# A change to a kernel

A Trainium2 kernel in raw Bass. Each change is traced through the code before it is run; then its result is given, and at the end why.

## The inputs

From the reference program:

~~~python
D_MODEL = 1024
BATCH = 1
SEQ = 512
DEPTH = 2
N_MEM = 256
HEAD_DIM = 64
MIX_WIDTH = 3 * D_MODEL // 4
MIX_HEADS = MIX_WIDTH // HEAD_DIM
MEM_HEADS = 4
MEM_WIDTH = MEM_HEADS * HEAD_DIM
NSA_KV_GROUPS = 4
NSA_GROUP_SIZE = MIX_HEADS // NSA_KV_GROUPS
KV_WIDTH = NSA_KV_GROUPS * HEAD_DIM
CMP_BLOCK = 32
CMP_STRIDE = 16
CMP_HIDDEN = 2 * HEAD_DIM
SEL_BLOCK = 64
SEL_TOPN = 16
WINDOW = 512
NSA_Q_BLOCK = 64
FORCE_SCORE = 1.0e4
NSA_IN = MIX_WIDTH + 6 * KV_WIDTH + 3 * MIX_HEADS + MEM_WIDTH
DECAY_LORA = 64
ICLR_LORA = 64
GATE_LORA = 160
RW_SHIFT = 3 * MIX_WIDTH + DECAY_LORA + ICLR_LORA + GATE_LORA
RW_IN = RW_SHIFT + MEM_WIDTH
GN_EPS = 64e-5
FFN_HIDDEN = -(-8 * D_MODEL // (3 * 256)) * 256
N_NSA = (DEPTH + 1) // 2
N_RWKV = DEPTH // 2
RMS_EPS = 1e-6
NEG_INF = -1e30
DEPTH_2 = 1
MEM_LEN = 256
D_MIX = D_MODEL
SSD_DIM = D_MIX // 2
SSD_HEAD_DIM = 64
SSD_HEADS = SSD_DIM // SSD_HEAD_DIM
SSD_GROUPS = 2
SSD_STATE = 64
CONV_K = 4
CHUNK = 128
SB_HEAD_DIM = 64
def setup_inputs(seed=0):
    out = dict(first_inputs(seed))
    for name, value in second_inputs(seed + 1).items():
        if name != "x":
            out[name + "_2"] = value
    return out
def setup_inputs(seed=0):
    import zlib
    import numpy as np
    out = dict(_drawn_inputs(seed))
    spreads = {}
    factors = {'norm_mem': 7.57,
     'rw_w2': 8.0,
     'rw_k_k': 2.924,
     'rw_lnx_b': 5.107,
     'norm_mix_g_2': 2.809,
     'conv_b_2': 4.397,
     'ssd_norm_g_2': 6.049,
     'sb_norm_g_2': 5.12,
     'norm_xa_g_2': 8.0,
     'norm_mem_g_2': 8.0,
     'norm_ff_g_2': 10.319,
     'final_g_2': 8.081}
    for name, (base, spread) in spreads.items():
        noise = np.random.default_rng([zlib.crc32(name.encode()), seed]).standard_normal(out[name].shape)
        drawn = base * np.exp(spread * noise) if base else spread * noise
        out[name] = __import__('jax').numpy.asarray(drawn.astype(out[name].dtype))
    for name, factor in factors.items():
        out[name] = (out[name] * factor).astype(out[name].dtype)
    return out
~~~

## The kernel

This version passes the check below. Parts that the changes do not touch are left out, as marked.

~~~python
import math
from contextlib import ExitStack
import numpy as np
import concourse.bass as bass
from concourse import mybir
F32 = mybir.dt.float32
F16 = mybir.dt.float16
BF16 = mybir.dt.bfloat16
ALU = mybir.AluOpType
ACT = mybir.ActivationFunctionType
AX = mybir.AxisListType
P = 128
D = 1024
KC = D // P
S = 512
TT = S // P
M = 256
HD = 64
# ... lines 19 to 30 left out
CH = 64
NCH = S // CH
JP = H1 // 2
# ... lines 34 to 57 left out
class Steps:
    def __init__(self, sem, *names):
        self.sem, self.names = sem, names
    def at(self, name, rnd):
        return rnd * len(self.names) + self.names.index(name) + 1
# ... lines 63 to 66 left out
def block_stack(nc, a, out, upto=None):
    ctx = ExitStack()
    with ctx:
        def sb(name, shape, dt=F32):
            return ctx.enter_context(nc.sbuf_tensor(name, shape, dt))
        def sem(name):
            return ctx.enter_context(nc.semaphore(name))
# ... lines 74 to 100 left out
        eps = sb("eps", [P, 5])
# ... lines 102 to 108 left out
        small = sb("small", [P, 6, 32])
        gates = small[:, :, :].rearrange("p a b -> p (a b)")[:, 0:TT * 36].rearrange("p (t n) -> p t n", t=TT)
# ... lines 111 to 124 left out
        consts = sem("consts")
        ident_ready = sem("ident_ready")
        vec_in = sem("vec_in")
# ... lines 128 to 147 left out
        normed = sem("normed")
# ... lines 149 to 160 left out
        att_exp = sem("att_exp")
        att_weight = sem("att_weight")
        att_turned = sem("att_turned")
        att_copied = sem("att_copied")
# ... lines 165 to 171 stand in the diff
        rp_sigma = sem("rp_sigma")
        rp_root = sem("rp_root")
        rp_exp = sem("rp_exp")
        rp_max = sem("rp_max")
# ... lines 176 to 189 left out
        gn_lo = sem("gn_lo")
        sd_v = sem("sd_v")
        sd_a = sem("sd_a")
        sc_t = sem("sc_t")
# ... lines 194 to 199 stand in the diff
        sb_logits = sem("sb_logits")
        sb_sums = sem("sb_sums")
        sb_min = sem("sb_min")
        sb_soft = sem("sb_soft")
# ... lines 204 to 217 left out
        def panel(*srcs):
            p = {"slot": len(panels) % NSLOT, "n": len(panels), "until": None}
            before = panels[-NSLOT]["level"] if len(panels) >= NSLOT else 0
            p["parts"] = [(f(wring[:, p["slot"], :]), src) for f, src in srcs]
# ... lines 222 to 231 left out
        def columns(w, c0, n, k=KC):
# ... lines 233 to 239 left out
        vec_dmas = []
        nrow = [0]
        def vrow(name, src, n):
            vec[name] = nrow[0]
            r = 0
            while r < n:
                j, o = divmod(nrow[0] + r, P)
                m = min(n - r, P - o)
                vec_dmas.append((rows[o:o + m, j, :], src[r:r + m, :]))
                r += m
            nrow[0] += n
        for nm in ("norm1", "norm_mem", "norm2"):
            vrow(nm, a[nm].rearrange("l (k p) -> (l k) p", p=P), 2 * KC)
        for nm in ("final_norm", "final_g_2"):
            vrow(nm, a[nm].rearrange("(k p) -> k p", p=P), KC)
        for nm in ("norm_mix_g_2", "norm_xa_g_2", "norm_mem_g_2", "norm_ff_g_2"):
            vrow(nm, a[nm].rearrange("l (k p) -> (l k) p", p=P), KC)
        for nm in ("ssd_norm_g_2", "sb_norm_g_2"):
            vrow(nm, a[nm].rearrange("l (k p) -> (l k) p", p=P), 4)
        vrow("rw_mu", a["rw_mu"][:, 0:20 * P].rearrange("l (k p) -> (l k) p", p=P), 20)
        for nm in ("rw_w0", "rw_a0", "rw_k_k", "rw_k_a", "rw_lnx_w", "rw_lnx_b"):
# ... lines 261 to 291 left out
        mem_panel = rows_panel(a["mem"], 2)
# ... lines 293 to 363 left out
        for c0, dst in ((MIX + 2 * KV, ksT), (MIX + 4 * KV, kwT), (MIX + 6 * KV + 36, qmT)):
# ... lines 365 to 418 left out
        def mem_groups(l, qm, pb, ptb):
            for c in range(2):
                ob = bank[6 + c % 2]
                for i in range(TT):
                    group(pb, ptb, slope=1.0, N=M, gates=None, first=None, ob=(i == 0),
                          units=[dict(q=qm[hf * HD:hf * HD + HD, c, i * P:i * P + P], k=kmT[l][hf * HD:hf * HD + HD, c, :],
                                      D=zeros[:, :], o=ob[hf * HD:hf * HD + HD, i * P:i * P + P], start=True,
# ... lines 426 to 450 left out
        wo_jobs = [None, None]
        wo_jobs[0] = residual(a["w_o"][0], hT, KC)
# ... lines 453 to 464 left out
        ffn = [swiglu(0)]
        rT, kT7, vT7 = blk(0, 6), blk(6, 6), blk(12, 6)
        kkT, bT, bonT = blk(18, 6), blk(24, 6), blk(30, 6)
        lo, lo2, lo3, qm1 = blk(36)[:, 0, :], blk(37)[:, 0, :], blk(38)[:, 0, :], blk(39, 2)
# ... lines 469 to 529 left out
        wo_jobs[1] = residual(a["w_o"][1], hT, KC)
# ... lines 531 to 550 left out
        zT, xbc, q2, k2, v2 = blk(0, 4), blk(4, 6), blk(10, 4), blk(14, 4), blk(18, 4)
# ... lines 552 to 565 left out
        for c0, dst, sc in ((1288, q2, HD ** -0.5), (1800, k2, 1.0)):
# ... lines 567 to 576 left out
        XD, Btok = blk(24, 4), blk(28)[:, 0, :]
        xd_tiles = [tile("v") for _ in range(4)]
# ... lines 579 to 582 left out
        ER = [blk(33)[:, 0, :], blk(34)[:, 0, :]]
        CT = [blk(35)[:, 0, :], blk(50)[:, 0, :]]
        XDD = [blk(22)[:, 0, :], blk(51)[:, 0, :]]
# ... lines 586 to 591 left out
        nsb = norm(yB, (h_hi[:, 4:8, :], h_lo[:, 4:8, :]), ("sb_norm_g_2", 0), 4, S, 1)
        wout_jobs = residual(a["w_out_2"][0], hT, KC)
        n2b = norm(xT, hT, ("norm_xa_g_2", 0), KC, S, 1)
# ... lines 595 to 602 left out
        for h in range(XH):
            ob = bank[6 + h % 2]
            for i2 in range(2):
                group((8, 10, 12, 20), (14, 16, 18), slope=1.0, N=M, gates=None, first=None, ob=(i2 == 0),
                      units=[dict(q=qx[:, h, i * P:i * P + P], k=kxT[:, h, :], D=zeros[:, :], o=ob[:, i * P:i * P + P],
# ... lines 608 to 612 left out
        n2c = norm(xT, hT, ("norm_ff_g_2", 0), KC, S, 1)
# ... lines 614 to 621 left out
        n2f = norm(xT, yT, ("final_g_2", 0), KC, S, 1)
# ... lines 623 to 625 left out
        for halves in (ffn[0][2], ffn[1][2], ff2_halves):
            for hf, ts, ps, h in halves:
                for w, k0, kk in ps:
                    if w is ps[-1][0]:
# ... lines 630 to 633 left out
        def read_out(eng, ts):
            for e, s_ in (("v", evac_v), ("a", evac_a)):
                n = [t.order for t in ts if t.eng == e]
                if n:
                    eng.wait_ge(s_, max(n) + 1)
# ... lines 639 to 648 left out
            def link(ins):
                n[0] += 1
                ins.then_inc(s_, 1)
                eng.wait_ge(s_, n[0])
            return link
        RC_T = Steps(rc_t, "ga", "gk", "tokb", "tokk", "tokv", "eye",
                     *[f"{x}{l}{h}" for l in range(1, 6) for x in "yt" for h in range(2)])
        RC_V = Steps(rc_v, "ga", "gk", "t0", *[f"t{l}{h}" for l in range(1, 6) for h in range(2)])
        RC_A = Steps(rc_a, "tokb", "tokk", "tokv", *[f"y{l}{h}" for l in range(1, 6) for h in range(2)])
# ... lines 658 to 664 stand in the diff
        block = ctx.enter_context(nc.Block())
# ... lines 666 to 671 stand in the diff
                    sp.dma_start(dst, src).then_inc(landed[p["slot"]], 16)
            o = out.rearrange("z (t p) d -> p (z t) d", p=P)
            for tt in range(TT):
                read_out(sp, out_tiles[2 * tt:2 * tt + 2])
                sp.dma_start(o[:, tt, :], out_sb[:, tt, :]).then_inc(out_sent, 16)
            sp.wait_ge(out_sent, 16 * TT)
        @block.gpsimd
        def _(pool):
# ... lines 680 to 693 left out
            for i, e in enumerate((EPS1, EPS2, EPS_GN, 1.0, 1e-24)):
                link(ms(eps[:, i:i + 1], e))
# ... lines 696 to 702 left out
            pool.nop().then_inc(consts, 1)
            link(ms(zeros[:], 0.0))
            link(ms(blockones[:], 0.0))
            for hf in range(2):
                s_ = slice(hf * HD, hf * HD + HD)
# ... lines 708 to 726 left out
            link(nc.gpsimd.iota(distc[:], pattern=[[-P, TT], [CS, NCMP]], base=CB - 1, channel_multiplier=-1,
                                allow_small_or_imprecise_dtypes=True))
            link(aff(out=distc[:], in_=distc[:], compare_op=ALU.is_ge, fill=NEG, base=-(CB - 1),
                     pattern=[[P, TT], [-CS, NCMP]], channel_multiplier=1))
            fill(triu[:], 1.0, ([[1, P]], 0, -1, 0.0))
            link(ms(state[:], 0.0))
            pool.nop().then_inc(consts, 1)
# ... lines 734 to 736 left out
            pool.nop().then_inc(consts, 1)
            for c in range(NCH):
# ... lines 739 to 741 left out
                for l in range(6):
# ... lines 743 to 746 left out
                    nc.gpsimd.tensor_tensor(jn(ALT[:, l % NALT, :]), GA[c % 2][:, :, 0:HD],
                                            level[:, l:l + 1, :].broadcast_to([P, JP, HD]), ALU.mult).then_inc(rc_p, 1)
            pool.wait_ge(rc_p, 6 * NCH)
            fill(triu_s, 1.0, ([[1, P]], -1, -1, 0.0))
            fill(ntril, -1.0, ([[-1, P]], 0, 1, 0.0))
# ... lines 752 to 757 stand in the diff
            seen = set()
            def opened(t):
                if t.n >= NBANK:
                    read_out(pe, [tiles[t.n - NBANK]])
            def arrived(w):
                if w["n"] not in seen:
                    seen.add(w["n"])
# ... lines 765 to 768 left out
            def products(t, sums, nm=None):
                opened(t)
                for v, prods in sums:
                    for i, p in enumerate(prods):
                        if p[2] is not None:
# ... lines 774 to 780 stand in the diff
                opened(t)
                for v, src in views:
                    last = nc.tensor.transpose(v, src, ident[0:src.shape[0], 0:src.shape[0]])
                last.then_inc(acc_full, 1)
            def norm_sum(nm, ks=None):
                for k in (range(nm["k"]) if ks is None else ks):
# ... lines 787 to 789 left out
            def gemm(jobs, nm=None, then=None):
                for n, j in enumerate(jobs):
                    products(j[0], j[1], nm)
                    if then is not None and n:
                        norm_sum(then, [n - 1])
                if then is not None:
                    norm_sum(then, [len(jobs) - 1])
            def split_sum(halves, h0, then):
                for hf, ts, ps, h in halves:
                    for t in ts:
                        opened(t)
                    for w, k0, kk in ps:
# ... lines 802 to 804 left out
                        for c, t in enumerate(ts):
                            for k in range(kk):
                                for i, (a_, b_) in enumerate((("hi", 0), ("hi", 1), ("lo", 0))):
                                    last = mm(bank[t.bank][:], w[a_][:, k, c * P:c * P + P], h[b_][:, k0 + k, :],
                                              start=(k0 + k == 0 and i == 0), stop=(w is ps[-1][0] and k == kk - 1 and i == 2))
                            if w is ps[-1][0]:
                                last.then_inc(acc_full, 1)
                        if w is not ps[-1][0]:
                            last.then_inc(panel_read, 1)
                        if hf == 1 and w is ps[0][0]:
                            norm_sum(then, range(4))
                norm_sum(then, range(4, 8))
# ... lines 817 to 832 left out
                            last = nc.tensor.transpose(bank[4 + w][:, t * P:t * P + P], g["P"][w][:, t * P:t * P + P], ident[:])
# ... lines 834 to 859 left out
            pe.wait_ge(consts, 1)
            pe.wait_ge(vec_in, 16 * len(vec_dmas))
# ... lines 862 to 906 left out
            pe.wait_ge(consts, 2)
# ... lines 908 to 926 left out
            def swiglu_pe(f):
                nm, jobs, halves, h0, then = f
# ... lines 929 to 944 left out
            pe.wait_ge(lora_in, 2)
# ... lines 946 to 965 left out
            pe.wait_ge(rp_done, JP)
# ... lines 967 to 976 left out
            def gram(c, name, src, b0):
                for j in range(JP):
                    for hs in halves2:
                        o = bank[b0 + j // 3][hs, (j % 3) * P:(j % 3) * P + P]
                        cs = slice(c * CH, c * CH + CH)
# ... lines 982 to 984 left out
            def tok(c, src, b_):
                cs = slice(c * CH, c * CH + CH)
                small_mm(b_, lambda hs, j: src[hs, j, cs], lambda hs, j: ident[hs, hs]).then_inc(rc_t, 1)
            for c in range(NCH + 1):
# ... lines 989 to 991 left out
                if d >= 0:
# ... lines 993 to 995 left out
                    for j in range(JP):
# ... lines 997 to 1009 left out
                if d >= 0:
                    pe.wait_ge(rs_a, d + 1)
                    for j in range(JP):
# ... lines 1013 to 1021 left out
                if d >= 0:
                    for j in range(JP):
# ... lines 1024 to 1047 left out
            pe.wait_ge(rs_v, RS_V.at("y", NCH - 1))
            gn_sum = lambda t, v: products(t, [(bank[t.bank][:], [(blockones[:], v, None)])])
            gn_sum(gn_tiles[0]["s"], rT[:, 0, :])
            for j in range(JP):
                if j + 1 < JP:
# ... lines 1053 to 1063 stand in the diff
                turned(t, [(bank[t.bank][:, (2 * kk + tt) * P:(2 * kk + tt) * P + P],
                            mem2_panel["v"][:, tt, (2 * k + kk) * P:(2 * k + kk) * P + P]) for kk in range(2) for tt in range(2)])
            norm_sum(mem2_norm)
            gemm(mem2_jobs, mem2_norm)
            norm_sum(n2a)
            if upto == "b1":
                return
            gemm(z_jobs, n2a)
            gemm(conv_jobs)
            gemm([dt_job])
            gemm(qkv_jobs)
            pe.wait_ge(conv_a, 12)
            for c, t in enumerate(xd_tiles):
                turned(t, [(bank[t.bank][:, k * P:k * P + P], xbc[:, k, c * P:c * P + P]) for k in range(4)])
            turned(bt_tile, [(bank[bt_tile.bank][:, c * P:c * P + P], xbc[:, 4, c * P:c * P + P]) for c in range(4)])
            pe.wait_ge(sd_v, 1)
            opened(ac_tile)
            mm(bank[ac_tile.bank][:, 0:32], triu[:], small[:, 1, :], start=True, stop=True)
            mm(bank[ac_tile.bank][:, 32:64], ones[:], small[:, 1, :], start=True, stop=True).then_inc(acc_full, 1)
            read_out(pe, xd_tiles + [bt_tile])
            pe.wait_ge(sd_v, 2)
            read_out(pe, [ac_tile])
            def ssd_rows(c):
                cs = slice(c * P, c * P + P)
                if c:
                    pe.wait_ge(sc_v, SC_V.at("m", c - 1))
                for h in range(SH):
                    mm(bank[4 + h // 4][:, (h % 4) * P:(h % 4) * P + P],
                       small[:, 1, c * 8 + h:c * 8 + h + 1].broadcast_to([P, P]), triu[:], start=True, stop=True)
                for g in range(SG):
                    gs = slice(g * HD, g * HD + HD)
                    last = mm(bank[(6, 2)[g]][:, 0:P], xbc[gs, 4, cs], xbc[gs, 5, cs], start=True, stop=True)
                last.then_inc(sc_t, 1)
            ssd_rows(0)
# ... lines 1098 to 1104 stand in the diff
                    g = h // 4
                    gs = slice(g * HD, g * HD + HD)
                    o = bank[(7, 1)[g]][(h % 2) * HD:(h % 2) * HD + HD, (h // 2 % 2) * P:(h // 2 % 2) * P + P]
                    last = mm(o, XD[:, c, h * HD:h * HD + HD], MM_[c % 2][g][:, (h % 4) * P:(h % 4) * P + P], start=True, stop=(c == 0))
# ... lines 1109 to 1114 stand in the diff
                last.then_inc(sf_t, 1)
            pe.wait_ge(sf_v, SF_V.at("st", TT - 1))
            norm_sum(nssd)
            read_out(pe, jobs_of(qkv_jobs))
            nu = 4 * SH
            pe.wait_ge(consts, 4)
            pe.wait_ge(rooted, nssd["j"] + 1)
            def logits(u):
                h, js = u // 4, 3 - u % 4
                hs = slice((h % 2) * HD, (h % 2) * HD + HD)
# ... lines 1125 to 1128 left out
            def later(u):
# ... lines 1130 to 1132 left out
                more = dict(start=False, stop=False, skip_group_check=True)
# ... lines 1134 to 1150 left out
                later(u)
                if u % 4 == 0 and u:
                    sb_values(u // 4 - 1)
            sb_values(SH - 1)
# ... lines 1155 to 1162 stand in the diff
            pe.wait_ge(att_out, nout[0])
            gemm(wxo_jobs, then=n2c)
            gemm(ff1_jobs, n2c)
            split_sum(ff2_halves, 2 * FT, n2f)
            pe.wait_ge(scaled, n2f["b"] + KC)
            for i, t in enumerate(out_tiles):
                tt, kh = divmod(i, 2)
                turned(t, [(bank[t.bank][:, k * P:k * P + P], yT[:, kh * 4 + k, tt * P:tt * P + P]) for k in range(4)])
        @block.scalar
# ... lines 1172 to 1180 stand in the diff
                    w = splits[at[0]]
                    act.wait_ge(landed[w["slot"]], w["level"])
                    if at[0] >= NSPLIT:
                        act.wait_ge(*splits[at[0] - NSPLIT]["read"])
                    A(w_hi[:, at[0] % NSPLIT, 0:w["size"]], wring[:, w["slot"], 0:w["size"]], ACT.Copy).then_inc(split_hi, 1)
                    at[0] += 1
            def tile_in(t):
                if t.split is not None:
                    split_to(splits_until(t.split + AHEAD, t.split))
                act.wait_ge(acc_full, t.n + 1)
            def copy_out(t, dst, v, scale=1.0):
                tile_in(t)
                A(dst, v, ACT.Copy if isinstance(scale, float) else ACT.Identity, scale=scale).then_inc(evac_a, 1)
            def norm_root(nm, ready=None):
                n = nm["n"]
                if nm["c"]:
                    act.wait_ge(normed, nm["c"])
                for k in range(nm["k"]):
                    if ready is not None:
# ... lines 1200 to 1202 left out
                    A(ntmp[:, k % 2, 0:n], nm["src"][:, k, 0:n], ACT.Square).then_inc(squared, 1)
# ... lines 1204 to 1206 left out
                link(A(rsb[:, 0:n], bank[4][:, 0:n], ACT.Ln, scale=1.0 / (nm["k"] * P), bias=eps[:, nm["eps"]:nm["eps"] + 1]))
                A(rsb[:, 0:n], rsb[:, 0:n], ACT.Exp, scale=-0.5).then_inc(rooted, 1)
# ... lines 1209 to 1230 left out
            def attention(name):
                g0, g1 = att_stage[name]
                def probs(g):
# ... lines 1234 to 1237 left out
                    for w in range(2):
                        last = A(g["P"][w][:, 0:g["N"]], g["s"][w][:, 0:g["N"]], ACT.Exp, scale=g["slope"],
                                 bias=g["st"][:, 1, w:w + 1], accum_out=g["st"][:, 2, w:w + 1])
# ... lines 1241 to 1262 left out
            def spread(jobs):
                for t, _, dst, v, c in jobs:
                    split_to(splits_until(t.split + AHEAD, t.split))
                    if t.eng == "a":
                        tile_in(t)
                        for g in range(2):
                            gs = slice(g * HD, g * HD + HD)
# ... lines 1270 to 1279 left out
            read_out(act, mem_tiles + x_tiles)
            split_to(splits_until(AHEAD, 0))
            for l in range(2):
                if l:
                    read_out(act, jobs_of(mem_jobs[0]))
# ... lines 1285 to 1289 left out
            for j in range(2):
                act.wait_ge(gelu_in, j + 1)
                A(ctmp[:], ctmp[:], ACT.Exp, scale=-2.0 * math.sqrt(2.0 / math.pi)).then_inc(gelu_exp, 1)
# ... lines 1293 to 1295 left out
            A(gates[:], gates[:], ACT.Exp, scale=-1.0).then_inc(gate_exp, 1)
# ... lines 1297 to 1299 left out
            A(CU[:], CU[:], ACT.Exp).then_inc(cmp_e, 1)
# ... lines 1301 to 1303 left out
            m = wo_jobs[0][0][0].split
# ... lines 1305 to 1309 left out
            def swiglu_act(f, jw):
                nm, jobs, halves, h0, then = f
# ... lines 1312 to 1321 left out
                norm_root(then, added_split(halves))
            if upto == "wo0":
                return
            swiglu_act(ffn[0], wo_jobs[0])
            if upto == "l0":
                return
            for t, _, dst, v, j, m in shift_jobs:
                tile_in(t)
                A(dst, v, ACT.Identity, scale=omu[0:m, j:j + 1]).then_inc(shifted, 1)
            act.wait_ge(evac_v, shift_jobs[-1][0].order + 1)
# ... lines 1332 to 1339 stand in the diff
                if j >= 2:
                    act.wait_ge(rp_done, j - 1)
                A(tmp[j % 2][3], kT7[:, j, :], ACT.Square, scale=col("rw_k_k", j)).then_inc(rp_square, 1)
            def rp_sigmoids(j):
                t, t_ = rp_tiles[j], tmp[j % 2]
                for i, (n, c0) in enumerate((("w", 0), ("a", 6))):
                    tile_in(t[n])
                    A(t_[i], bank[t[n].bank][:], ACT.Exp, scale=-1.0, bias=ncols[:, c0 + j:c0 + j + 1]).then_inc(evac_a, 1)
                act.wait_ge(evac_a, t["a"].order + 1)
                for i in range(2):
                    last = A(t_[i], t_[i], ACT.Ln, bias=eps[:, 3:4])
                link(last)
                for i in range(2):
                    last = A(t_[i], t_[i], ACT.Exp, scale=-1.0)
# ... lines 1354 to 1356 left out
                link(A(t_[2], t_[2], ACT.Ln))
                A(t_[2], t_[2], ACT.Exp, scale=-0.5).then_inc(rp_root, 1)
            rp_squares(0)
            rp_sigmoids(0)
            for j in range(JP):
                t_ = tmp[j % 2]
                if j + 1 < JP:
                    rp_squares(j + 1)
                act.wait_ge(rp_scan, j + 1)
                A(t_[6], t_[5], ACT.Exp, scale=-S0)
                A(t_[5], t_[5], ACT.Exp, scale=S0)
                A(t_[3], t_[0], ACT.Exp, scale=S0).then_inc(rp_exp, 1)
                if j + 1 < JP:
# ... lines 1370 to 1372 left out
            m = wo_jobs[1][0][0].split
# ... lines 1374 to 1395 left out
            for j in range(JP):
                if j + 1 < JP:
# ... lines 1398 to 1400 left out
                A(gtmp[j][1], bank[t.bank][:], ACT.Ln, scale=1.0 / HD, bias=eps[:, 2:3]).then_inc(evac_a, 1)
                act.wait_ge(evac_a, t.order + 1)
                A(gtmp[j][1], gtmp[j][1], ACT.Exp, scale=-0.5).then_inc(gn_root, 1)
                if j:
                    gn_high(j - 1)
            gn_high(JP - 1)
            if upto == "gn":
                return
            swiglu_act(ffn[1], wo_jobs[1])
# ... lines 1410 to 1414 left out
            read_out(act, mem2_tiles)
# ... lines 1416 to 1423 left out
            for t, _, dst, v, c in conv_jobs:
                tile_in(t)
                A(dst, v, ACT.Identity, scale=col("conv_w_2", 18 + c), bias=col("conv_b_2", c)).then_inc(conv_a, 1)
            act.wait_ge(conv_v, 6)
            for c in range(6):
                A(xbc[:, c, :], xbc[:, c, :], ACT.Silu).then_inc(conv_a, 1)
            exp_ln()
            plain(qkv_jobs)
            A(bcast[:, 44:52], bcast[:, 44:52], ACT.Exp)
            act.wait_ge(gates_ready, 2)
            link(A(small[:, 2, :], small[:, 2, :], ACT.Exp))
            A(small[:, 2, :], small[:, 2, :], ACT.Ln, bias=eps[:, 3:4]).then_inc(sd_a, 1)
            copy_out(bt_tile, Btok, bank[bt_tile.bank][:])
            act.wait_ge(sd_v, 2)
            A(small[:, 3:5, :], small[:, 3:5, :], ACT.Exp).then_inc(sd_a, 1)
# ... lines 1439 to 1445 stand in the diff
                act.wait_ge(sc_v, SC_V.at("seg", c))
                for h in range(SH):
                    v = SEG[h // 4][:, (h % 4) * P:(h % 4) * P + P]
                    last = A(v, v, ACT.Exp, bias=small[:, 5, c * 8 + h:c * 8 + h + 1])
                last.then_inc(sc_a, 1)
            act.wait_ge(sd_v, 3)
            norm_root(nssd)
            def soft(u):
                v = T1[u % 2][:, (3 - u % 4) * P:S]
                act.wait_ge(sb_min, u + 1)
                A(v, v, ACT.Exp).then_inc(sb_exp, 1)
                act.wait_ge(sb_exp, u + 1)
                A(v, v, ACT.Ln, bias=eps[:, 3:4]).then_inc(sb_ln, 1)
            soft(0)
            for u in range(4 * SH):
# ... lines 1461 to 1466 left out
                A(WT[:, js, js * P:S], bank[4 + u % 3][:, js * P:S], ACT.Exp).then_inc(sb_weight, 1)
            act.wait_ge(sb_out, SH // 2)
            norm_root(nsb)
            norm_root(n2b, added(wout_jobs))
# ... lines 1471 to 1473 left out
            for t, _, j, v in ff1_jobs:
# ... lines 1475 to 1477 left out
                A(hraw[0][:, j % 2, :], v, ACT.Relu, scale=FF_SCALE).then_inc(shifted, 1)
# ... lines 1479 to 1487 left out
        def _(dve):
# ... lines 1489 to 1499 left out
            def tile_in(t):
                if t.split is not None:
                    split_to(splits_until(t.split + AHEAD, t.split))
                dve.wait_ge(acc_full, t.n + 1)
            def copy_out(t, dst, v, scale=1.0):
# ... lines 1505 to 1507 left out
                else:
                    V.tensor_scalar(dst, v, scale, None, ALU.mult).then_inc(evac_v, 1)
# ... lines 1510 to 1514 left out
            def norm_apply(nm):
                dve.wait_ge(rooted, nm["j"] + 1)
                n, pair_ = nm["n"], isinstance(nm["dst"], tuple)
                def rest(k):
                    dve.wait_ge(cast, nm["c"] + k + 1)
                    V.tensor_tensor(nm["dst"][1][:, k, 0:n], ntmp[:, k % 2, 0:n], nm["dst"][0][:, k, 0:n],
                                    ALU.subtract).then_inc(normed, 1)
                for k in range(nm["k"]):
                    dst = ntmp[:, k % 2, 0:n] if pair_ else nm["dst"][:, k, 0:n]
                    if pair_ and k >= 2:
                        dve.wait_ge(normed, nm["c"] + k - 1)
                    V.scalar_tensor_tensor(dst, nm["src"][:, k, 0:n], col(nm["gain"][0], nm["gain"][1] + k),
                                           rsb[:, 0:n], ALU.mult, ALU.mult).then_inc(scaled, 1)
# ... lines 1528 to 1531 left out
            def add_residual(jobs):
                for t, _, k, v in jobs:
                    tile_in(t)
                    V.tensor_tensor(xT[:, k, :], xT[:, k, :], v, ALU.add).then_inc(evac_v, 1)
            def add_split(halves, scale=1.0):
                for hf, ts, ps, h in halves:
                    for w, _, _ in ps:
                        split_to(splits_until(w["m"] + AHEAD, w["m"]))
                    for c, t in enumerate(ts):
                        tile_in(t)
                        x_ = xT[:, 4 * hf + c, :]
                        V.scalar_tensor_tensor(x_, bank[t.bank][:], scale, x_, ALU.mult, ALU.add).then_inc(evac_v, 1)
# ... lines 1544 to 1546 left out
            def attention(name):
                g0, g1 = att_stage[name]
                def shape(g):
# ... lines 1550 to 1556 left out
                    V.tensor_scalar(g["st"][:, 1, :], g["st"][:, 0, :], -g["slope"], None, ALU.mult).then_inc(att_max, 1)
                def weigh(g):
                    st = g["st"]
# ... lines 1560 to 1588 left out
            V.tensor_scalar(omu[:, 20:21], MUC(20), -1.0, 1.0, ALU.mult, ALU.add).then_inc(cols_ready, 1)
# ... lines 1590 to 1598 left out
            for t, _, dst, v, c in cmp_jobs:
                split_to(splits_until(t.split + AHEAD, t.split))
                if t.eng == "v":
                    tile_in(t)
                    for g in range(2):
                        gs = slice(g * HD, g * HD + HD)
# ... lines 1605 to 1608 left out
            for j in range(2):
# ... lines 1610 to 1613 left out
                V.tensor_scalar(h_, bank[t.bank][:, 0:G1 * NCMP], cbias[:], None, ALU.add).then_inc(evac_v, 1)
# ... lines 1615 to 1628 left out
            V.tensor_tensor(gates[:], v, bcast[:, 0:36].unsqueeze(1).broadcast_to([P, TT, 36]), ALU.add).then_inc(evac_v, 1)
# ... lines 1630 to 1632 left out
            link(V.tensor_scalar(gates[:], gates[:], 1.0, None, ALU.add))
            link(V.reciprocal(gates[:], gates[:]))
# ... lines 1635 to 1638 left out
            dve.wait_ge(consts, 2)
            dve.wait_ge(cmp_s, 1)
            c48 = lambda i: cst[:, i, :]
            bc = lambda i: c48(i).unsqueeze(2).broadcast_to([P, 48, NCMP])
            for i in range(TT):
                for e in range(2):
                    x0 = i * H1 + 6 * e
                    last = V.tensor_tensor(CU[:, x0:x0 + 6, :], bank[2 * i + e][:, 0:6 * NCMP].rearrange("p (x n) -> p x n", x=6),
                                           distc[:, i:i + 1, :].broadcast_to([P, 6, NCMP]), ALU.add)
# ... lines 1648 to 1651 left out
            cu4 = CU.rearrange("p (i x) n -> p i x n", i=TT)
            V.tensor_tensor(cu4, cu4, cslope[:].unsqueeze(1).unsqueeze(3).broadcast_to([P, TT, H1, NCMP]),
                            ALU.mult).then_inc(cmp_u, 1)
            dve.wait_ge(cmp_e, 1)
            link(V.tensor_reduce(c48(1), CU[:], AX.X, ALU.add))
            link(V.tensor_scalar(c48(1), c48(1), 1.0e-30, None, ALU.max))
            link(V.reciprocal(c48(2), c48(1)))
            for e in range(2):
                w4 = c48(2).rearrange("p (i e a r) -> p i e a r", i=TT, e=2, a=2)[:, :, e]
# ... lines 1661 to 1666 left out
            m = wo_jobs[0][0][0].split
            split_to(splits_until(m + AHEAD, m))
            attention("nsa")
            add_residual(wo_jobs[0])
            def swiglu_dve(f):
                nm, jobs, halves, h0, then = f
# ... lines 1673 to 1683 left out
                norm_apply(then)
            if upto == "wo0":
                return
            swiglu_dve(ffn[0])
            if upto == "l0":
                return
            for t, _, dst, v, j, m in shift_jobs:
# ... lines 1691 to 1701 stand in the diff
                t = rp_tiles[j]["n"]
                tile_in(t)
                V.tensor_scalar(tmp[j % 2][2], bank[t.bank][:], 1.0e-24, None, ALU.max).then_inc(evac_v, 1)
                dve.wait_ge(evac_v, t.order + 1)
# ... lines 1706 to 1711 left out
            for j in range(JP):
                t0_, t1_, t2_, t3_, t4_, t5_, t6_ = tmp[j % 2]
                dve.wait_ge(rp_sigma, j + 1)
                link(V.tensor_tensor_scan(t5_, keep[:], t0_, 0.0, ALU.mult, ALU.add))
# ... lines 1716 to 1719 left out
                link(V.tensor_scalar(t2_, t1_, -1.0, col("rw_k_a", j), ALU.add, ALU.mult))
                link(V.scalar_tensor_tensor(kT7[:, j, :], t2_, 1.0, kT7[:, j, :], ALU.add, ALU.mult))
# ... lines 1722 to 1724 left out
                if j + 1 < JP:
# ... lines 1726 to 1733 left out
            rp_bonus(JP - 1)
            dve.wait_ge(rp_done, JP)
            if upto == "rp":
                return
            m = wo_jobs[1][0][0].split
            split_to(splits_until(m + AHEAD, m))
            h3_ = lambda v: v.rearrange("p (h j n) -> p h j n", h=2, j=3)
            eyes = eye2[:].unsqueeze(1).unsqueeze(1).broadcast_to([P, 2, 3, HD])
            cm = causal.unsqueeze(1).broadcast_to([P, 3, P])
# ... lines 1743 to 1748 left out
            for c in range(NCH + 1):
                prep, d = c < NCH, c - 1
                ds = slice(d * CH, d * CH + CH)
# ... lines 1752 to 1759 left out
                if d >= 0:
# ... lines 1761 to 1764 left out
                    V.tensor_tensor(state[:], state[:], pc[:, :, d:d + 1].broadcast_to([P, JP, HD]), ALU.mult).then_inc(rs_v, 1)
# ... lines 1766 to 1772 left out
                V.tensor_tensor(T2[:, :, 0, :].rearrange("p h (j n) -> p h j n", j=3),
                                h3_(bank[5][:, 0:384]), eyes, ALU.add).then_inc(rc_v, 1)
                for l in range(1, 6):
                    for h in range(2):
# ... lines 1777 to 1779 left out
                        if l < 5:
                            t_ = T2[:, h, :, :].rearrange("p w n -> p (w n)")
                            V.tensor_tensor(t_, t_, b_[:, 0:384], ALU.add).then_inc(rc_v, 1)
                        else:
                            V.tensor_tensor(TTf[c % 2][:, 3 * h:3 * h + 3, :],
                                            T2[:, h, 1, :].rearrange("p (j n) -> p j n", j=3),
                                            b_[:, 192:384].rearrange("p (j n) -> p j n", j=3), ALU.add).then_inc(rc_v, 1)
            def gn_centre(j):
                t = gn_tiles[j]["s"]
                tile_in(t)
                V.scalar_tensor_tensor(rT[:, j, :], bank[t.bank][:], -1.0 / HD, rT[:, j, :], ALU.mult, ALU.add).then_inc(evac_v, 1)
                dve.wait_ge(evac_v, t.order + 1)
                dve.nop().then_inc(gn_centred, 1)
            def gn_rest(j):
                dve.wait_ge(mix_hi, j + 1)
                V.tensor_tensor(h_lo[:, j, :], rT[:, j, :], h_hi[:, j, :], ALU.subtract).then_inc(gn_lo, 1)
# ... lines 1796 to 1809 left out
            swiglu_dve(ffn[1])
# ... lines 1811 to 1822 left out
            for n, (t, _, dst, v, c) in enumerate(conv_jobs):
                split_to(splits_until(t.split + AHEAD, t.split))
                dve.wait_ge(conv_a, n + 1)
                for s_ in (1, 2):
                    link(V.scalar_tensor_tensor(dst[:, s_:S], v[:, 0:S - s_], col("conv_w_2", 6 * (3 - s_) + c), dst[:, s_:S],
                                                ALU.mult, ALU.add))
                V.scalar_tensor_tensor(dst[:, 3:S], v[:, 0:S - 3], col("conv_w_2", c), dst[:, 3:S],
                                       ALU.mult, ALU.add).then_inc(evac_v, 1)
# ... lines 1831 to 1834 left out
            s8 = lambda i: small[:, i, :]
            s48 = lambda i: small[:, i, :].rearrange("p (c h) -> p c h", c=4)
            V.tensor_tensor(s48(0), v, bcast[:, 36:44].unsqueeze(1).broadcast_to([P, TT, 8]), ALU.add).then_inc(evac_v, 1)
# ... lines 1838 to 1842 left out
            dve.wait_ge(sd_a, 1)
            link(V.tensor_scalar(s8(0), s8(0), 0.0, None, ALU.max))
            link(V.tensor_tensor(s8(0), s8(0), s8(2), ALU.add))
            link(V.tensor_scalar(s8(2), s8(0), -1.0, None, ALU.mult))
            V.tensor_tensor(s48(1), s48(2), bcast[:, 44:52].unsqueeze(1).broadcast_to([P, TT, 8]), ALU.mult).then_inc(sd_v, 1)
            h3 = lambda v_: v_.rearrange("p (h d) -> p h d", h=8)
            for c, t in enumerate(xd_tiles):
                tile_in(t)
                V.tensor_tensor(h3(XD[:, c, :]), h3(bank[t.bank][:]),
                                small[:, 0, c * 8:c * 8 + 8].unsqueeze(2).broadcast_to([P, 8, HD]), ALU.mult).then_inc(evac_v, 1)
# ... lines 1853 to 1856 left out
            V.tensor_tensor(s8(3), s8(5), ab[:, 32:64], ALU.add).then_inc(evac_v, 1)
            dve.wait_ge(evac_v, ac_tile.order + 1)
            dve.nop().then_inc(sd_v, 1)
            dve.wait_ge(sd_a, 2)
            q4 = lambda v_: v_.rearrange("p (h l) -> p h l", h=4)
            dve.wait_ge(consts, 4)
            def ssd_prep(c):
                cs = slice(c * P, c * P + P)
                dve.wait_ge(sc_a, SC_A.at("er", c))
                if c:
                    dve.wait_ge(sc_v, SC_V.at("m", c - 1))
# ... lines 1868 to 1883 stand in the diff
                cs = slice(c * P, c * P + P)
                dve.wait_ge(sf_t, SF_T.at("y", c))
                for k in range(4):
                    last = V.scalar_tensor_tensor(yS[:, k, cs], xbc[:, k, cs], dskip[:, k:k + 1],
                                                  bank[(7, 1)[k // 2]][:, (k % 2) * P:(k % 2) * P + P],
                                                  ALU.mult, ALU.add)
                last.then_inc(sf_v, 1)
                dve.wait_ge(sf_t, SF_T.at("st", c))
                for g in range(2):
                    gs = slice(g * HD, g * HD + HD)
                    pv_ = bank[3][gs, 0:256].rearrange("p (h d) -> p h d", h=4)
                    cd = small[gs, 4, c * 8 + 4 * g:c * 8 + 4 * g + 4].unsqueeze(2).broadcast_to([HD, 4, HD])
                    if c == 0:
                        last = V.tensor_copy(SST[gs], pv_)
                    else:
                        link(V.tensor_tensor(SST[gs], SST[gs], cd, ALU.mult))
                        last = V.tensor_tensor(SST[gs], SST[gs], pv_, ALU.add)
                last.then_inc(sf_v, 1)
                dve.wait_ge(sf_v, SF_V.at("st", c))
            ssd_prep(0)
            for c in range(TT):
                if c + 1 < TT:
# ... lines 1906 to 1935 left out
            norm_apply(nsb)
            if upto == "sb":
                return
            add_residual(wout_jobs)
            norm_apply(n2b)
# ... lines 1941 to 1974 left out
~~~

## The check

Each version is built for the chip and then run in the instruction-level simulator with its race detector on. The run must end, and the outputs must be finite and agree with the reference within bounds. A version can fail by a data race, a semaphore race, a deadlock, NaN or inf, wrong values, a read of memory that it has not written, or a refusal by the build. The simulator fills memory that was never written with NaN and refuses most reads of bytes that still belong to an earlier tile. The race detector takes semaphore waits and drains, with what follows from them, as order. Queue order serves between TensorE's matmuls and transposes, except in the row-tile case below; on another engine it does not order a compute instruction's write after an earlier compute instruction's read, whatever the distance. It also counts as data races, when nothing orders them, two engines on one PSUM bank and 32-partition quadrant, reads included; two matmuls from different row tiles of one tiling mode into one bank and quadrant; and two Pool instructions in which different Q7 cores both read or both write the same 16 partitions, the cores being counted from each operand's start partition. A wait on an engine's compute instruction covers its earlier compute instructions. Most reads of SBUF or PSUM bytes last written under another tensor's name are refused, padding included.

## Change 1, to the kernel above

~~~diff
--- before.py
+++ after.py
@@ -165,7 +165,6 @@
         att_pv = sem("att_pv")
         att_out = sem("att_out")
         shifted = sem("shifted")
-        lora_pre = sem("lora_pre")
         lora_mid = sem("lora_mid")
         lora_in = sem("lora_in")
         rp_square = sem("rp_square")
@@ -194,6 +193,8 @@
         sc_v = sem("sc_v")
         sf_t = sem("sf_t")
         sf_v = sem("sf_v")
+        ssd_xdd = sem("ssd_xdd")
+        ssd_ct = sem("ssd_ct")
         sc_a = sem("sc_a")
         conv_a = sem("conv_a")
         conv_v = sem("conv_v")
@@ -658,7 +659,7 @@
         RS_T = Steps(rs_t, "x", "u", "y", "s")
         RS_V = Steps(rs_v, "x", "y", "s")
         SF_T = Steps(sf_t, "y", "st")
-        SC_V = Steps(sc_v, "seg", "xdd", "m", "ct")
+        SC_V = Steps(sc_v, "seg", "m")
         SF_V = Steps(sf_v, "y", "st")
         SC_A = Steps(sc_a, "er", "e")
         jobs_of = lambda jobs: [j[0] for j in jobs]
@@ -666,6 +667,10 @@
         @block.sync
         def _(sp):
             for p in panels:
+                if p is mem_panel:
+                    sp.wait_ge(consts, 1)
+                    for dst, src in vec_dmas:
+                        sp.dma_start(dst, src).then_inc(vec_in, 16)
                 if p["n"] >= NSLOT:
                     sp.wait_ge(*panels[p["n"] - NSLOT]["until"])
                 for dst, src in p["parts"]:
@@ -752,6 +757,24 @@
             fill(hide_gt, 0.0, ([[1, P]], 0, -1, NEG))
             fill(hide_ge, 0.0, ([[1, P]], -1, -1, NEG))
             pool.nop().then_inc(consts, 1)
+            read_out(pool, xd_tiles)
+            pool.wait_ge(sd_a, 2)
+            for c in range(TT):
+                cs = slice(c * P, c * P + P)
+                if c >= 2:
+                    pool.wait_ge(sf_t, SF_T.at("st", c - 2))
+                nc.gpsimd.tensor_tensor(XDD[c % 2].rearrange("p (h d) -> p h d", h=8), XD[:, c, :].rearrange("p (h d) -> p h d", h=8),
+                                        small[:, 3, c * 8:c * 8 + 8].unsqueeze(2).broadcast_to([P, 8, HD]),
+                                        ALU.mult).then_inc(ssd_xdd, 1)
+                pool.wait_ge(ssd_xdd, c + 1)
+                pool.wait_ge(sc_a, SC_A.at("er", c))
+                for g in range(2):
+                    gs = slice(g * HD, g * HD + HD)
+                    last = nc.gpsimd.tensor_tensor(CT[c % 2][gs, :].rearrange("p (h l) -> p h l", h=4),
+                                                   ER[g][gs, :].rearrange("p (h l) -> p h l", h=4),
+                                                   xbc[gs, 5, cs].unsqueeze(1).broadcast_to([HD, 4, P]), ALU.mult)
+                last.then_inc(ssd_ct, 1)
+                pool.wait_ge(ssd_ct, c + 1)
         @block.tensor
         def _(pe):
             mm = nc.tensor.matmul
@@ -774,7 +797,8 @@
                             arrived(p[2])
                         if nm is not None and (nm["j"], p[3]) not in seen:
                             seen.add((nm["j"], p[3]))
-                            pe.wait_ge(normed, nm["c"] + p[3] + 1)
+                            if p[3] < nm["k"]:
+                                pe.wait_ge(nm.get("sem", normed), nm["c"] + p[3] + 1)
                         last = mm(v, p[0], p[1], start=(i == 0), stop=(i == len(prods) - 1))
                 last.then_inc(acc_full, 1)
             def turned(t, views):
@@ -1053,11 +1077,10 @@
                     gn_sum(gn_tiles[j + 1]["s"], rT[:, j + 1, :])
                 pe.wait_ge(gn_square, j + 1)
                 gn_sum(gn_tiles[j]["q"], gtmp[j][0])
-            pe.wait_ge(gn_lo, JP)
             pe.wait_ge(att_out, groups[att_stage["mem1"][1] - 1]["out0"] + 1)
             if upto == "gn":
                 return
-            gemm(wo_jobs[1], then=ffn[1][0])
+            gemm(wo_jobs[1], dict(j="gn", c=0, k=JP, sem=gn_lo), then=ffn[1][0])
             swiglu_pe(ffn[1])
             arrived(mem2_panel)
             for k, t in enumerate(mem2_tiles):
@@ -1098,7 +1121,8 @@
             for c in range(TT):
                 if c + 1 < TT:
                     ssd_rows(c + 1)
-                pe.wait_ge(sc_v, SC_V.at("ct", c))
+                pe.wait_ge(sc_v, SC_V.at("m", c))
+                pe.wait_ge(ssd_ct, c + 1)
                 if c:
                     pe.wait_ge(sf_v, SF_V.at("st", c - 1))
                 for h in range(SH):
@@ -1109,6 +1133,7 @@
                     if c:
                         last = mm(o, SST[gs, h % 4, :], CT[c % 2][gs, (h % 4) * P:(h % 4) * P + P], start=False, stop=True)
                 last.then_inc(sf_t, 1)
+                pe.wait_ge(ssd_xdd, c + 1)
                 for g in range(SG):
                     last = mm(bank[3][g * HD:g * HD + HD, 0:256], Btok[:, c * P + g * HD:c * P + g * HD + HD],
                               XDD[c % 2][:, g * 256:g * 256 + 256], start=True, stop=True)
@@ -1155,8 +1180,7 @@
             norm_sum(nsb)
             if upto == "sb":
                 return
-            pe.wait_ge(normed, nsb["c"] + 4)
-            gemm(wout_jobs, then=n2b)
+            gemm(wout_jobs, dict(j="y", c=nsb["c"] - 4, k=KC), then=n2b)
             gemm(xq_jobs, n2b)
             read_out(pe, jobs_of(xq_jobs))
             attention("xa")
@@ -1172,9 +1196,6 @@
         def _(act):
             A = nc.scalar.activation
             link = chained(act, chain_a)
-            act.wait_ge(consts, 1)
-            for dst, src in vec_dmas:
-                act.dma_start(dst, src).then_inc(vec_in, 16)
             at = [0]
             def split_to(m):
                 while at[0] <= m:
@@ -1332,8 +1353,16 @@
             plain(qm1_jobs)
             A(lo[0:64, :], lo[0:64, :], ACT.Tanh).then_inc(lora_in, 1)
             exp_ln()
-            A(lo2, lo2, ACT.Exp, scale=-1.0)
-            A(lo3[0:32, :], lo3[0:32, :], ACT.Exp, scale=-1.0).then_inc(lora_pre, 1)
+            low = (lo2, lo3[0:32, :])
+            for v in low:
+                last = A(v, v, ACT.Exp, scale=-1.0)
+            link(last)
+            for v in low:
+                last = A(v, v, ACT.Ln, bias=eps[0:v.shape[0], 3:4])
+            link(last)
+            for v in low:
+                last = A(v, v, ACT.Exp, scale=-1.0)
+            last.then_inc(lora_in, 1)
             attention("mem1")
             S0 = -DECAY
             def rp_squares(j):
@@ -1439,7 +1468,7 @@
             for c in range(TT):
                 act.wait_ge(sc_t, c + 1)
                 if c:
-                    act.wait_ge(sc_v, SC_V.at("ct", c - 1))
+                    act.wait_ge(ssd_ct, c)
                 for g in range(2):
                     last = A(ER[g], bank[4 + g][:], ACT.Exp)
                 last.then_inc(sc_a, 1)
@@ -1691,11 +1720,6 @@
                 split_to(splits_until(t.split + AHEAD, t.split))
                 dve.wait_ge(shifted, j + 1)
                 V.scalar_tensor_tensor(dst[:, 1:S], v[:, 0:S - 1], MUC(j)[0:m], dst[:, 1:S], ALU.mult, ALU.add).then_inc(evac_v, 1)
-            dve.wait_ge(lora_pre, 1)
-            V.tensor_scalar(lo3[0:32, :], lo3[0:32, :], 1.0, None, ALU.add)
-            link(V.tensor_scalar(lo2, lo2, 1.0, None, ALU.add))
-            V.reciprocal(lo3[0:32, :], lo3[0:32, :])
-            V.reciprocal(lo2, lo2).then_inc(lora_in, 1)
             attention("mem1")
             dve.wait_ge(consts, 3)
             def rp_bound(j):
@@ -1868,16 +1892,9 @@
                 for g in range(2):
                     last = V.tensor_tensor(q4(SEG[g]), q4(bank[4 + g][:]), hide_gt.unsqueeze(1).broadcast_to([P, 4, P]), ALU.add)
                 last.then_inc(sc_v, 1)
-                V.tensor_tensor(h3(XDD[c % 2]), h3(XD[:, c, :]), small[:, 3, c * 8:c * 8 + 8].unsqueeze(2).broadcast_to([P, 8, HD]),
-                                ALU.mult).then_inc(sc_v, 1)
                 dve.wait_ge(sc_a, SC_A.at("e", c))
                 for g in range(2):
                     last = V.tensor_tensor(q4(MM_[c % 2][g]), q4(SEG[g]), bank[(6, 2)[g]][:, 0:P].unsqueeze(1).broadcast_to([P, 4, P]),
-                                           ALU.mult)
-                last.then_inc(sc_v, 1)
-                for g in range(2):
-                    gs = slice(g * HD, g * HD + HD)
-                    last = V.tensor_tensor(q4(CT[c % 2][gs, :]), q4(ER[g][gs, :]), xbc[gs, 5, cs].unsqueeze(1).broadcast_to([HD, 4, P]),
                                            ALU.mult)
                 last.then_inc(sc_v, 1)
             def ssd_finish(c):
~~~

### Trace

1. The diff, in order.
 - Semaphore `lora_pre` goes; `ssd_xdd` and `ssd_ct` are added.
 - `SC_V` shrinks from four steps to two, "seg" and "m".
 - The sync queue issues `vec_dmas` before `mem_panel`, after `consts` 1.
 - Pool computes `XDD[c % 2]` and `CT[c % 2]` from `XD`, `small[:, 3]`, `ER` and `xbc` block 5.
 - `products` takes a semaphore through `nm.get("sem", normed)` and skips indices at or above `nm["k"]`.
 - `wo_jobs[1]` waits on `gn_lo` per k; the wait for `JP` goes.
 - The PE SSD loop waits on "m", `ssd_ct` and `ssd_xdd`.
 - `wout_jobs` waits on `normed` per k.
 - ACT loses its `consts` wait and the vector DMAs.
 - The sigmoid of `lo2` and `lo3` moves from DVE to ACT as Exp, Ln, Exp.
 - ACT waits `ssd_ct` before rewriting `ER`. DVE loses `XDD` and `CT`.

2. Vector DMAs. Can `vec_in` fail to fill? `sp.wait_ge(consts, 1)` depends on Pool only, and each transfer adds 16; PE waits `16 * len(vec_dmas)`, the full total, so partial completions of several transfers cannot satisfy it. `p is mem_panel` needs `rows_panel` to return the object stored in `panels`. That helper is left out, but `arrived(mem2_panel)` reads `w["n"]` and `mem2_panel["v"]` is a key, so the returned object has the panel dictionary's form. The number of panels before `mem_panel` is not printed. The wait for `consts` stands in front of the slot wait, and nothing there shows a cycle.

3. ACT without `consts` 1. Does ACT read `eps` too early? The printed uses of `eps` come after `read_out(act, mem_tiles + x_tiles)` or a `squared`/bank 4 exchange. PE waits `consts` 1 before producing the `mem_tiles`, and the evacuations follow `acc_full`. Splitting uses `ACT.Copy` on `wring`, with `landed` waited. ACT lines 1270 to 1279 are left out; no printed line reads a constant early.

4. `wo_jobs[1]`. JP is 6 (12 heads / 2) and KC is 8. For k=0 the wait is `gn_lo` 1, for k=3 it is 4, for k=5 it is 6; k=6 and 7 skip it and rest on the kept `att_out` wait for "mem1". Is the high half covered too? `gn_rest(j)` waits `mix_hi` j+1 before writing `h_lo[:, j, :]` and incrementing, so one wait covers both. Key ("gn", k) cannot collide with the numeric `nm["j"]`. That residual products carry `p[3]` is on a left-out line. Did the removed wait guard PSUM? Tile banks are guarded by `opened`, which reads out tile n−NBANK, and bank 4 is rewritten by `norm_sum` only behind ACT's squares. No cycle: PE has issued all group-norm sums before the first wait, and the printed `gn_high` calls stand ahead of `swiglu_act(ffn[1], ...)`.

5. `wout_jobs`. With base `nsb["c"] - 4`, k=0 waits `nsb["c"] - 3`, k=3 waits `nsb["c"]`, k=4 waits `nsb["c"] + 1`, k=7 waits `nsb["c"] + 4`. The upper four match `h_hi[:, 4:8, :]` and `h_lo[:, 4:8, :]`. For the lower four, what if `nssd` is not the norm directly before? `norm_root(nsb)` waits `normed` at `nm["c"]` before its squares, and PE has passed `norm_sum(nsb)`, so all earlier norms are complete anyway.

6. The earlier start of `wout_jobs` could meet attention readers of the low banks. ACT waits `sb_out` at `SH // 2` before squaring, and PE's `norm_sum(nsb)` depends on those squares. ACT's own reads precede them. The incrementer of `sb_out` is not printed; the squares read `yB`, which the outputs must already have reached. `norm_sum(n2b)` on bank 4 follows n2b's squares, which follow nsb's linked Ln read. No open collision appears.

7. LoRA sigmoid. Exp(-x), then Ln(1 + e), then Exp(-ln) gives 1/(1+e^-x). `eps` column 3 holds 1.0 in `(EPS1, EPS2, EPS_GN, 1.0, 1e-24)`, and `eps[0:v.shape[0], 3:4]` gives 128 and 32 rows. The Trainium skill (VectorE page) warns that same-engine order does not make a read after write safe; here `link(last)` waits after each of the first two pairs and covers the earlier of the two. `lora_in` gets 1 from Tanh and 1 from the last Exp, both on ACT, and PE waits 2. The earlier shift writes are behind `act.wait_ge(evac_v, ...)`.

8. DVE without `lora_pre`. Its next work is `attention("mem1")`. The removed wait ordered only the removed arithmetic in the printed lines; attention has its own exchanges with PE and ACT.

9. SSD counts. DVE increments `sc_v` for seg at 2c+1 and m at 2c+2: 1,2 for c=0; 5,6 for c=2; 7,8 for c=3. Both removed increments match the removed names. `ssd_rows(c+1)` still waits m of c, which follows "e" and hence both ACT and DVE reads of banks 4 and 5.

10. Pool inputs. `read_out(pool, xd_tiles)` covers the DVE writes of `XD`. `sd_a` 2 covers `small[:, 3]` and, ACT's Silu instructions being earlier, `xbc`. `ER` comes under `SC_A.at("er", c)`, 1, 3, 5, 7. All operands are in SBUF, so the rule that GpSimd cannot reach PSUM holds. Shapes are [128,8,64] against a broadcast, and [64,4,128] on matching start partitions.

11. Pool buffers. `XDD[0]` is rewritten at c=2 after `sf_t` st 0 (value 2), and `XDD[1]` at c=3 after value 4. `CT` of c−2 was read in "y", earlier than that st. ACT rewrites `ER` at c after `ssd_ct` >= c, so `CT` of c−1 is complete. First use of blocks 22, 51, 35 and 50: earlier DVE and ACT work is behind `evac_v` and `sd_a`, and PE's behind the consumed xd tiles.

12. Q7 cores. XDD starts at partition 0, so cores 4-7 own 64-127. The g=1 half of CT starts at 64, which counts as cores 0-3 on the same partitions. That would be a race without order, as the Trainium skill's GPSIMD page says consecutive Pool instructions are no barrier. `pool.wait_ge(ssd_xdd, c + 1)` separates XDD from CT, and `pool.wait_ge(ssd_ct, c + 1)` separates CT from the next XDD. The two CT halves touch disjoint partitions, and the second's increment covers the first.

13. PE consumption and cycles. PE reads `CT` after `ssd_ct` c+1 and `XDD` after `ssd_xdd` c+1. Trip 0: X0, C0, X1 and C1 need no PE read of `XDD`; C1 needs sc_t 2, issued after m 0. X2 waits st 0, which needs only X0 and C0. Trip 3: X3 waits st 1, reached before PE needs it. Later reuse follows `finish(3)`, behind st 3, and so behind all Pool work.

14. Weighing. The riskiest access is Pool's `CT` write at start partition 64 beside full-width `XDD`; `pool.wait_ge(ssd_xdd, c + 1)` and its `ssd_ct` counterpart close it. What remains rests on left-out lines: the form of `rows_panel`, `p[3]` in `residual`, and ACT's first lines. No printed line leads to a fault, so a pass is forecast.

Verdict before the run: it passes the check (chance of passing: 84 in 100).

### Result

The version passed the check.

## Why change 1 passed

A near version failed with a data race:

~~~text
RaceCondition: Serialization hazard (Pool instruction with Q7 core 4 reading SBUF partitions 64-79 then Pool instruction with Q7 core 0 reading SBUF partitions 64-79): the earlier instruction is Pool instruction #169 and engine Pool is only synchronized with Pool instructions through #168 when the current instruction issues; two Q7 cores both reading, or both writing, the same 16 SBUF partitions at the same time can corrupt data and hang the Pool engine (seen on trn2 hardware). Make the Pool engine wait for the earlier instruction's completion before it issues the current one.
Earlier instruction:
[cut]
~~~

From that version to this one:

~~~diff
--- before.py
+++ after.py
@@ -767,4 +767,5 @@
                                         small[:, 3, c * 8:c * 8 + 8].unsqueeze(2).broadcast_to([P, 8, HD]),
                                         ALU.mult).then_inc(ssd_xdd, 1)
+                pool.wait_ge(ssd_xdd, c + 1)
                 pool.wait_ge(sc_a, SC_A.at("er", c))
                 for g in range(2):
@@ -774,4 +775,5 @@
                                                    xbc[gs, 5, cs].unsqueeze(1).broadcast_to([HD, 4, P]), ALU.mult)
                 last.then_inc(ssd_ct, 1)
+                pool.wait_ge(ssd_ct, c + 1)
         @block.tensor
         def _(pe):
~~~

The easiest place to break is Pool's own sequence. The `XDD` multiply spans 128 partitions from start 0, so core 4 reads partitions 64-79. The g=1 half of `CT` has `gs` starting at 64, and cores are counted from the operand's start, so core 0 reads those same partitions.

The deciding rule comes from the check and the message: two Pool instructions in which different cores both read, or both write, the same 16 partitions need a completion wait or an explicit drain between them. The Trainium skill's GPSIMD page adds that consecutive Pool instructions are no barrier between cores.

The near version lacked both waits. Its message names core 4, then core 0, on partitions 64-79, with Pool synchronized only through #168 while the earlier instruction is #169. In the loop that the two added waits touch, the only core 4 then core 0 reads of partitions 64-79 are `XDD` followed by the g=1 `CT`. Hunk 1, `pool.wait_ge(ssd_xdd, c + 1)`, orders it; `pool.wait_ge(sc_a, ...)` waits on ACT and does not cover the multiply just issued.

Hunk 2, `pool.wait_ge(ssd_ct, c + 1)`, closes the reverse pair, core 0 in `CT` and then core 4 in the next trip's `XDD`. For c=1 no other wait stands between them, and the later `sf_t` waits reach back only to c-2. A version with hunk 1 alone was not run.

On a chip. No chip run of this version is shown, and a pass in the simulator leaves that open.

The trace in hindsight. The forecast was right. Step 12 decided it: it counted cores from the start partition, found the clash between `XDD` and the g=1 half of `CT`, and named both waits. Recounted: "m" is 2c+2, `SC_A` "er" is 1, 3, 5, 7, and `sf_t` "st" is 2 and 4 for trips 0 and 1. Steps 2, 3, 4, 6 and 11 rested partly on left-out lines: `rows_panel`, ACT's first lines, `p[3]` in `residual`, the incrementer of `sb_out`, and the earlier users of blocks 22, 51, 35 and 50. The pass settles these doubts for the simulator only.

To carry over. When elementwise work moves to Pool, count the Q7 cores from each operand's start partition, and require a completion wait or an explicit drain between a full-width instruction and one that starts at partition 64 where different cores both read, or both write, the same 16 partitions, in both directions around the loop.
